# A change to a kernel

A Trainium2 kernel in Tile. Each change is traced through the code before it is run; then its result is given, and at the end why.

## The inputs

From the reference program:

~~~python
D_MODEL = 1024
BATCH = 1
SEQ = 128
DEPTH = 2
DEC_BATCH = 1
DEC_SEQ = 512
PAST_LEN = 256
GRID_W = 64
HEAD_DIM = 64
MIX_WIDTH = D_MODEL
GROUP_W = MIX_WIDTH // 4
H_A = GROUP_W // HEAD_DIM
KV_A = 2
H_B = GROUP_W // HEAD_DIM
KV_B = 2
WINDOW = 128
ATT_BLOCK = 128
ROPE_BASE = 10000.0
W_C = GROUP_W
C_BLOCKS = 4
C_BLOCK_W = W_C // C_BLOCKS
CONV_W = 4
CONV_PAD_L = 2
LRU_C = 8.0
H_D = GROUP_W // HEAD_DIM
RET_CHUNK = 128
D_FF = 2816
N_MOD = 9
EPS = 1e-6
NEG_INF = -1e30
IN_SPLITS = (H_A * HEAD_DIM, KV_A * HEAD_DIM, KV_A * HEAD_DIM,
             H_B * HEAD_DIM, KV_B * HEAD_DIM, KV_B * HEAD_DIM,
             W_C, W_C,
             GROUP_W, GROUP_W, GROUP_W, GROUP_W)
IN_WIDTH = sum(IN_SPLITS)
kernel_name = 'hybrid_prefix_diffusion_step'
_first_inputs = setup_inputs
_narrow_inputs = setup_inputs
~~~

The reference program's inputs, by name, type and shape:

~~~text
x_prompt: float32 [1, 128, 1024]
x_sample: float32 [1, 512, 1024]
cache_a_k: float32 [1, 2, 256, 2, 64]
cache_a_v: float32 [1, 2, 256, 2, 64]
cache_b_k: float32 [1, 2, 256, 2, 64]
cache_b_v: float32 [1, 2, 256, 2, 64]
state_c: float32 [1, 2, 2, 256]
state_d: float32 [1, 2, 2, 4, 64, 64]
c: float32 [1, 1024]
c_ctx: float32 [1024]
norm1_g: float32 [2, 1024]
norm2_g: float32 [2, 1024]
norm3_g: float32 [2, 1024]
w_mod: float32 [2, 1024, 9216]
b_mod: float32 [2, 9216]
ffn1_wg: float32 [2, 1024, 2816]
ffn1_wu: float32 [2, 1024, 2816]
ffn1_wd: float32 [2, 2816, 1024]
ffn2_wg: float32 [2, 1024, 2816]
ffn2_wu: float32 [2, 1024, 2816]
ffn2_wd: float32 [2, 2816, 1024]
w_in: float32 [2, 1024, 2560]
w_out: float32 [2, 1024, 1024]
a_qn: float32 [2, 64]
a_kn: float32 [2, 64]
a_sink: float32 [2, 4]
b_qn: float32 [2, 64]
b_kn: float32 [2, 64]
c_conv_w: float32 [2, 4, 256]
c_conv_b: float32 [2, 256]
c_wa: float32 [2, 2, 4, 64, 64]
c_ba: float32 [2, 2, 256]
c_wx: float32 [2, 2, 4, 64, 64]
c_bx: float32 [2, 2, 256]
c_lambda: float32 [2, 2, 256]
d_theta: float32 [2, 2, 4]
d_norm_g: float32 [2, 256]
~~~

## The kernel

This version passes the check below. Parts that the changes do not touch are left out, as marked.

~~~python
import concourse.bass as bass
import concourse.tile as tile
from concourse import mybir
F32 = mybir.dt.float32
F32R = mybir.dt.float32r
BF = mybir.dt.bfloat16
AF = mybir.ActivationFunctionType
OP = mybir.AluOpType
AX = mybir.AxisListType.X
L = 2
T = 640
CTX = 128
KC = 8
FF = 22
PARTS = ((0, 4), (4, 8), (8, 12), (12, 16), (16, 19), (19, 22))
PLAIN = ((5, 4), (4, 3))
ONPOOL = (1, 1)
SUMS = (2, 1)
CONSTS = 4
NMOD = ((48, 40), (40, 0))
AHEAD = 2
DEEP = 7
TICKS = (3.0, 0.3, 0.8, 1.0)
HALF = ((320, 640), (0, 320))
EPS = 1e-6
SLOT = 648
NSLOT = 41
NTHIN = 14
NALT = 5
NWIDE = 15
NLAST = (6, 3)
LEAD = 1
APART = (0, 6, 7)
SUM_AT = 50
BC_AT = 80
SUM1 = 1
BC1 = 4
ORDER = (
    "CaCCCCvLvrLarvvvLLLbsLvpLrprbrssrqsrsrLsptrsLpppqLp|!sputpLsptcqpcmccpMmqMmmcqtMmMmmqmMMmmqMqMcmcqMm"
    "MuqmmqqccMMMmmmucMmMnnnuNcNNnnNnMNnnMNNmMncNncnnNNcnnNnNmnNNNMnNnNNnMccnMNNN",) * L
def segs(a, b):
    out = []
    if a < CTX:
        out.append((a, min(b, CTX), 1))
    if b > CTX:
        out.append((max(a, CTX), b, 0))
    return out
def trunk(tc, A, O):
    nc = tc.nc
    V, S, G, PE, D = nc.vector, nc.scalar, nc.gpsimd, nc.tensor, nc.sync
    from contextlib import ExitStack, nullcontext
    with ExitStack() as es:
        cp = es.enter_context(tc.tile_pool(name="const", bufs=1))
        lp = es.enter_context(tc.tile_pool(name="layer", bufs=1))
        wp = es.enter_context(tc.tile_pool(name="work", bufs=NSLOT))
        pp = es.enter_context(tc.tile_pool(name="wide", bufs=NWIDE))
        sm = es.enter_context(tc.tile_pool(name="small", bufs=4))
        psum = {}
        def banks(two, one):
            if psum:
                psum["cm"].__exit__(None, None, None)
            psum["cm"] = tc.tile_pool(name="psum", bufs=1, space=bass.MemoryType.PSUM, reuse_waits="tile")
            psum.update(pool=psum["cm"].__enter__(), two=two, one=one)
        banks(3, 2)
        alt = {}
        def other():
            if alt:
                alt["cm"].__exit__(None, None, None)
            alt["cm"] = tc.tile_pool(name="alt", bufs=1, reuse_waits="tile")
            alt.update(pool=alt["cm"].__enter__(), n=0)
        def slot(name, dt=F32, w=SLOT):
            return wp.tile([128, w], dt, tag="w", name=name)
        def thin(name, w):
            return alt["pool"].tile([128, w], F32, tag="t", name=name, bufs=NTHIN)
        def tslot(name):
            alt["n"] += 1
            if alt["n"] > NALT:
                return slot(name, F32R, T)
            return alt["pool"].tile([128, T], F32R, tag="T", name=name, bufs=NALT)
        def wide(name, w=1024, dt=F32):
            return pp.tile([128, w], dt, tag="wide", name=name)
        def small(name, w, p=128):
            return sm.tile([p, w], F32, tag=name, name=name)
        def psS(name):
            return psum["pool"].tile([128, 1024], F32, tag="S", name=name, bufs=psum["two"])
        def psM(name):
            return psum["pool"].tile([128, 512], F32, tag="M", name=name, bufs=psum["one"])
        def load(name, w, src=None, dt=F32, pool=None, p=128):
            t = (pool or cp).tile([p, w], dt, name=name, tag=name)
            D.dma_start(out=t, in_=A[name] if src is None else src)
            return t
        def bcast(name, w, off=0, pool=None, tag=None):
            t = (pool or cp).tile([128, w], F32, name=tag or name, tag=tag or name)
            src = A[name]
            D.dma_start(out=t, in_=bass.AP(tensor=src.tensor, offset=src.offset + off, ap=[[0, 128], [1, w]]))
            return t
# ... lines 97 to 100 left out
        x = [cp.tile([128, T], F32, name=f"x{d}") for d in range(KC)]
# ... lines 102 to 107 left out
        ng32 = cp.tile([128, L * 24], F32, name="ng32")
        nb1 = cp.tile([128, KC], F32, name="nb1")
        ones = cp.tile([128, 1], F32, name="ones")
        V.memset(ones, 1.0)
        neghalf = cp.tile([128, 16], F32, name="neghalf")
# ... lines 113 to 117 left out
        tiles = {}
        fetched = {}
        def fetch(upto):
            while state["raw"] <= min(upto, len(raws) - 1):
                i = state["raw"]
                ap, n = raws[i]
                raw = wide("raw")
                dst = raw[:, :n]
                if len(ap.shape) == 3:
                    dst = dst.rearrange("p (a b) -> p a b", a=ap.shape[1])
                elif len(ap.shape) == 4:
                    dst = dst.rearrange("p (a b c) -> p a b c", a=ap.shape[1], b=ap.shape[2])
                D.dma_start(out=dst, in_=ap)
                tiles[i] = raw
                state["raw"] += 1
        def parts(src, n):
            if n <= 512:
                t = wide("wp", dt=F32R)
                hi, lo = t[:, :n], t[:, 512:512 + n]
            else:
                hi, lo = wide("whi", dt=F32R)[:, :n], wide("wlo", dt=F32R)[:, :n]
            def go():
                S.activation(hi, src, AF.Copy)
                V.tensor_sub(lo, src, hi.bitcast(F32))
            if state["hold"] is None:
                go()
            else:
                state["hold"].append(go)
            return hi, lo
        def take(ahead=2, deep=0):
            i = state["taken"]
            state["taken"] += 1
            while state["ready"] <= min(i + ahead, len(items) - 1):
                r, make = items[state["ready"]]
                fetch(r)
                fetched[state["ready"]] = make()
                state["ready"] += 1
            fetch(items[min(i + ahead + deep, len(items) - 1)][0])
            return fetched.pop(i)
        def plain(ap, n):
            raws.append((ap, n))
            r = len(raws) - 1
            items.append((r, lambda: parts(tiles.pop(r)[:, :n], n)))
        def halved(ap, n):
            raws.append((ap, 2 * n))
            r = len(raws) - 1
            items.append((r, lambda: parts(tiles[r][:, :n], n)))
            items.append((r, lambda: parts(tiles.pop(r)[:, n:2 * n], n)))
        def seven(gate, up):
            raws.append((gate, 1024))
            raws.append((up, 1024))
            r = len(raws) - 1
            st = {}
            def a11():
                st["g"] = tiles.pop(r - 1)
                return parts(st["g"][:, :512], 512)
            def s1():
                st["u"] = u = tiles.pop(r)
                st["s"] = wide("ws")
                V.tensor_add(st["s"][:, :512], u[:, :512], u[:, 512:])
                return parts(st["s"][:, :512], 512)
            def s2():
                V.tensor_sub(st["s"][:, 512:], st["s"][:, :512], st["g"][:, :512])
                return parts(st["s"][:, 512:], 512)
            def s4():
                st["s4"] = wide("ws")
                V.tensor_sub(st["s4"][:, :512], st["g"][:, 512:], st["s"][:, 512:])
                return parts(st["s4"][:, :512], 512)
            def s3():
                V.tensor_sub(st["s4"][:, 512:], st["g"][:, :512], st["u"][:, :512])
                return parts(st["s4"][:, 512:], 512)
            items.append((r - 1, a11))
            for make in (s1, s2, s4, s3, lambda: parts(st["g"][:, 512:], 512), lambda: parts(st["u"][:, 512:], 512)):
                items.append((r, make))
        def plan():
# ... lines 193 to 211 left out
        def ffn_units(l, w):
            for k0, k1 in PARTS:
                for f in range(k0, k1):
                    gu = [A["wgu"][l, w, f, i] for i in range(2)]
                    if f < PLAIN[l][w]:
                        for ap in gu:
                            plain(ap, 1024)
                    else:
                        seven(*gu)
                n = (k1 - k0) * 128
                for d in range(0, KC, 2):
                    halved(A["wd"][l, w, d:d + 2, :, k0 * 128:k1 * 128].rearrange("d p n -> p d n"), n)
        plan()
        def mm3(out, wh, wl, xh, xl, first, last, more=False):
            PE.matmul(out, wh, xh, start=first, stop=False, skip_group_check=more)
            PE.matmul(out, wh, xl, start=False, stop=False, skip_group_check=more)
            mark["pe"] = PE.matmul(out, wl, xh, start=False, stop=last, skip_group_check=more)
        def split(src, name, w=T):
            h = slot(name + "h", F32R, w)
            l = slot(name + "l", F32R, w)
            S.activation(h, src, AF.Copy)
            V.tensor_sub(l, src, h.bitcast(F32))
            return h, l
# ... lines 235 to 237 left out
        def mod_step(n=1):
            while n > 0 and modpos["i"] < len(modq):
                modq[modpos["i"]]()
                modpos["i"] += 1
                n -= 1
        def mod_until(key):
            while key not in modt:
                mod_step()
        cond = {}
        def load_cond():
            for c in range(2):
                t = wide("cond", 1024)
                src = A["cond"]
                D.dma_start(out=t, in_=bass.AP(tensor=src.tensor, offset=src.offset + c * 1024, ap=[[0, 128], [1, 1024]]))
                S.activation(t, t, AF.Silu)
                cond[c] = t
        def mod_row(l, g, k, c):
            if (l, g) not in modraw:
                modraw[(l, g)] = sm.tile([128, 2, KC], F32, tag="modraw", name="modraw", bufs=3)
            if c == 0:
                modraw["w"] = wide("wm")
                D.dma_start(out=modraw["w"], in_=A["wmod"][l, g * 8 + k])
            junk = slot("junk", BF, 1024)
            V.scalar_tensor_tensor(junk, modraw["w"], 1.0, cond[c], OP.mult, OP.mult,
                                   accum_out=modraw[(l, g)][:, c, k:k + 1])
        def mod_tick(l, g, k, c):
            def go():
                mod_row(l, g, k, c)
                if k == KC - 1 and c == 1:
                    mod_post(l, g, 0, KC)
            return go
        early = {}
        def after_start(n=""):
            st = ExitStack()
            for m in ("dma", "act" + n, "dve" + n):
                st.enter_context(tc.issue_after(mark[m].ins))
            return st
        def mod_load(k):
            early[k] = []
            for g in range(2):
                for i in range(2):
                    w = slot("wm", F32, 512)
                    mark["dma"] = D.dma_start(out=w, in_=A["wm0"][g * 8 + k, :, 512 * i:512 * i + 512])
                    early[k].append(w)
        def mod_first(k):
            p = psM("mod")
            for g in range(2):
                for i in range(2):
                    w = early[k][2 * g + i]
                    for q in range(4):
                        PE.matmul(p[32 * q:32 * q + 32, g * 128:g * 128 + 128], cs[:, 128 * i + 32 * q:128 * i + 32 * q + 32],
                                  w[:, q * 128:q * 128 + 128], start=i == 0, stop=i == 1)
            row = slot("mrow", F32, 256)
# ... lines 291 to 297 left out
        def mod_post(l, g, k0, k1, raw=None):
            if k0 == 0:
                modfin[(l, g)] = cp.tile([128, 2, KC], F32, name=f"mod{g}", tag=f"mod{g}", bufs=1)
# ... lines 301 to 328 left out
        def sumsq(d, a, b, apart):
            sq = nst.setdefault("sq", {})
            if d in apart and d not in sq:
                sq[d] = slot("sq", F32, T)
            if d in apart:
                S.activation(sq[d][:, a:b], x[d][:, a:b], AF.Square)
            else:
                t = slot("sqt", F32, T)
                S.activation(t[:, a:b], x[d][:, a:b], AF.Square)
                mark["sum"] = V.tensor_add(sq[0][:, a:b], sq[0][:, a:b], t[:, a:b])
# ... lines 339 to 352 left out
        def norm_bcast(half, p=None):
            r = nst[half]
            p = psM("nbc") if p is None else p
            for j in range(4):
                PE.transpose(p[:, 80 * j:80 * j + 80], r[:80, j:j + 1].to_broadcast([80, 128]), idn[:80, :80])
            nst[("b", half)] = p
        def norm_t(half, k, sc, t=None):
            a, b = HALF[half]
            p = nst[("b", half)]
            t = slot("nt", F32, T) if t is None else t
            for s0, s1, c in segs(a, b):
                V.scalar_tensor_tensor(t[:, s0:s1], x[k][:, s0:s1], sc[:, c, k:k + 1], p[:, s0 - a:s1 - a],
                                       OP.mult, OP.mult)
            return t
        def norm_h(half, k, h, t, sh, keep=False):
            a, b = HALF[half]
            if k not in h:
# ... lines 370 to 402 left out
        def quarters(h, q):
            for j, t4 in enumerate(q["t4"]):
                th, tl = h[j]
                S.activation(th[:, 320:], t4[:, 320:], AF.Copy)
                V.tensor_sub(tl[:, 320:], t4[:, 320:], th[:, 320:].bitcast(F32))
            one, two = slice(0, 320), slice(320, 640)
            cut = lambda t, c: (t[0][:, c], t[1][:, c])
            return {"11": [cut(h[j], one) for j in range(4)], "21": [cut(h[j + 4], one) for j in range(4)],
                    "22": [cut(h[j + 4], two) for j in range(4)], "t1": [cut(q["t12"][j], one) for j in range(4)],
                    "t2": [cut(q["t12"][j], two) for j in range(4)], "t4": [cut(h[j], two) for j in range(4)],
                    "t3": [cut(q["t3"][j // 2], (one, two)[j % 2]) for j in range(4)]}
        def gemm(out, unit, xs, a, b, off=0, nk=KC, ks=None, base=0):
            wh, wl = unit
            for k in range(nk) if ks is None else ks:
                w0 = off + k * 128
                xh, xl = xs[k]
                mm3(out[:, a - base:b - base], wh[:, w0:w0 + 128], wl[:, w0:w0 + 128], xh[:, a:b], xl[:, a:b], k == 0, k == nk - 1)
# ... lines 420 to 480 left out
        def ffn(l, w, nxt, nmod):
# ... lines 482 to 486 left out
            def tick(kind):
                acc[0] += TICKS[kind]
                if not cond or nmod == 0:
                    return
                if acc[1] is None:
                    acc[1] = acc[0] - TICKS[kind]
                    acc.append(modpos["i"])
                want = acc[2] + int(2 * nmod * min(1.0, (acc[0] - acc[1]) / (total - acc[1]) + 1e-9))
                mod_step(want - modpos["i"])
# ... lines 496 to 499 left out
            def strassen(q):
                X = psS("x")[:, :320]
                Y = psM("y")[:, :320]
                Z = psM("z")[:, :320]
# ... lines 504 to 533 left out
            for pi, (k0, k1) in enumerate(PARTS):
# ... lines 535 to 576 left out
                for _ in down(KC, 1, k1 - k0, hid, range(k0, k1), gate, end and nxt, n=NLAST[0]):
                    if not end:
                        tick(2)
        def down(nd, per, nk, xs, ks, gate, final=False, halves=False, n=0):
            def evac(d, pv, a, b, base=0):
                for s0, s1, c in segs(a, b):
                    V.scalar_tensor_tensor(x[d][:, s0:s1], pv[:, s0 - base:s1 - base], gate[:, c, d:d + 1], x[d][:, s0:s1],
                                           OP.mult, OP.add)
                if final:
                    sumsq(d, a, b, APART)
# ... lines 587 to 626 left out
        C = {}
        def mixer_consts():
# ... lines 629 to 631 left out
            idb = cp.tile([128, 128], BF, name="idb")
# ... lines 633 to 637 left out
            negsink = cp.tile([128, L * 4], F32, name="negsink")
            V.tensor_scalar(negsink, sink, -1.0, None, OP.mult)
            stc = cp.tile([128, L, 2, 2], F32, name="stc")
            temps = wide("temps")
            used = [0]
            def tiny(name, w):
                if name in ("lru_n", "lru_p", "lg", "nlg", "kdec", "dgain8"):
                    return cp.tile([128, w], F32, name=name)
                used[0] += w
                return temps[:, used[0] - w:used[0]]
            def atanh2(z, w, nm):
                z2 = tiny(nm + "z2", w)
                V.tensor_mul(z2, z, z)
                r = tiny(nm + "r", w)
                V.memset(r, 2.0 / 17.0)
                for k in range(7, -1, -1):
                    V.tensor_mul(r, r, z2)
                    V.tensor_scalar(r, r, 2.0 / (2 * k + 1), None, OP.add)
                V.tensor_mul(r, r, z)
                return r
# ... lines 658 to 721 left out
        def mixers(l):
            rcos, rsin, masks, idb, blk2, ccol, sink, negsink, stc, lru_n, lru_p, lg, nlg, kdec, dgain8 = [C[n] for n in "rcos rsin masks idb blk2 ccol sink negsink stc lru_n lru_p lg nlg kdec dgain8".split()]
            cc = ccol
            CW = lambda j, c: cc[:, l * 10 + c * 5 + j:l * 10 + c * 5 + j + 1]
            o1 = 10 * L
            BA = lambda d, c: cc[:, o1 + l * 4 + d * 2 + c:o1 + l * 4 + d * 2 + c + 1]
            o2 = 14 * L
            BX = lambda d, c: cc[:, o2 + l * 4 + d * 2 + c:o2 + l * 4 + d * 2 + c + 1]
# ... lines 730 to 732 left out
            DG = lambda c: dgain8[:, l * 2 + c:l * 2 + c + 1]
            SN = lambda d, c: lru_n[:, l * 4 + d * 2 + c:l * 4 + d * 2 + c + 1]
# ... lines 735 to 737 left out
            s0 = lp.tile([128, 2, 2, 64], F32, name="s0")
# ... lines 739 to 747 left out
            def tchunk(name):
                u = take()
                v = psS(name)[:, 192:832]
                for a, b in HALF:
                    gemm(v, u, h, a, b)
                return v
            ys = []
            def conv(v, c):
                xp = slot("xp")
                G.memset(xp[:, 0:2], 0.0)
                G.memset(xp[:, 130:133], 0.0)
                G.memset(xp[:, 645:646], 0.0)
                S.activation(xp[:, 2:130], v[:, 0:128], AF.Copy)
                S.activation(xp[:, 133:645], v[:, 128:640], AF.Copy)
                y = slot("y")
                V.tensor_scalar(y[:, :643], xp[:, 2:645], CW(2, c), CW(4, c), OP.mult, OP.add)
                for j in (0, 1, 3):
                    V.scalar_tensor_tensor(y[:, :643], xp[:, j:j + 643], CW(j, c), y[:, :643], OP.mult, OP.add)
                ys.append(y)
            conv(vcx, 0)
            act = {}
            def gates(c):
                y = ys[c]
                out = []
                for d in range(2):
                    for ax in range(2):
                        p = psS("gate")[:, 190:833]
                        wgt = wg[:, (d * 2 + ax) * 2 + c, :]
                        PE.matmul(p[:, 0:322], wgt, y[:, 0:322], start=True, stop=True)
                        PE.matmul(p[:, 322:643], wgt, y[:, 322:643], start=True, stop=True)
                        t = slot("ri")
                        act["sig"] = S.activation(t[:, :643], p, AF.Sigmoid, bias=BA(d, c) if ax == 0 else BX(d, c))
                        out.append(t)
                return out
            def gelu_in(v):
                x2 = slot("x2", F32, T)
                cy = slot("cy", F32, T)
                S.activation(x2, v, AF.Square)
                S.activation(cy, v, AF.Copy)
                V.tensor_scalar(x2, x2, 0.044715, 1.0, OP.mult, OP.add)
                G.tensor_mul(x2, x2, cy)
                return x2, cy
            cys, gts = [], []
            def branch():
                conv(tchunk("cx"), 1)
                yield
                for c in range(2):
                    cys.append(gelu_in(tchunk("cy")))
                    yield
                    gts.append(gates(c))
                    yield
            def behind(name):
                return tc.issue_after(act[name].ins) if name in act else nullcontext()
            def lru():
                hs = {}
# ... lines 803 to 825 left out
                for c in range(2):
                    for d in range(2):
                        r, i, a = hs[c, d]
                        G.tensor_mul(i[:, :643], i[:, :643], r[:, :643])
                        if d == 0:
                            V.tensor_tensor_scan(r[:, 0:128], a[:, 0:128], i[:, 0:128], 0.0, OP.mult, OP.add)
                            V.tensor_tensor_scan(r[:, 131:643], a[:, 131:643], i[:, 131:643], H0(d, c), OP.mult, OP.add)
                            V.tensor_copy(stc[:, l, 0, c:c + 1], r[:, 127:128])
                        else:
                            for s0_, s1_, ini in ((0, 128, 0.0), (131, 643, H0(d, c))):
                                V.tensor_tensor_scan(r[:, s0_:s1_][:, ::-1], a[:, s0_:s1_][:, ::-1],
# ... lines 837 to 844 left out
                    V.scalar_tensor_tensor(g[:, 128:640], g[:, 128:640], 0.5, rf[:, 131:643], OP.mult, OP.mult)
                    mixed[4 + c] = split(g, "mx")
                    yield
            qT, kT, qd, kc, dvn = {}, {}, {}, {}, {}
            def dproj(c):
# ... lines 850 to 854 left out
                for d in range(2):
                    t = slot("ed", F32, 512)
                    with behind("sqrt" if "sqrt" in act else "sig"):
                        act["tanh"] = S.activation(t, t1, AF.Exp, scale=lg[:, 12 * l + 8 + d * 2 + c:12 * l + 8 + d * 2 + c + 1])
                    e.append(t)
                qT[c] = split(v, "dq")
                V.tensor_mul(e[0], e[0], v[:, 128:640])
                t = slot("qdb", F32, 512)
# ... lines 863 to 866 left out
                kh, kl = slot("dkh", F32R, T), slot("dkl", F32R, T)
                S.activation(kh, v, AF.Copy, scale=0.125)
                V.scalar_tensor_tensor(kl, v, 0.125, kh.bitcast(F32), OP.mult, OP.subtract)
                kT[c] = (kh, kl)
                kc[c] = thin("kc", 128)
                S.activation(kc[c], v[:, 0:128], AF.Copy, scale=0.125)
                yield
            def dvalues():
                us = [take(2), take(1)]
                for c in range(2):
                    dvn[c] = slot("dvn", F32, T)
                yield
                for b in range(5):
                    p = nat_block(us, b, 4, 256)
                    for c in range(2):
                        S.activation(dvn[c][:, b * 128:b * 128 + 128], p[:, c * 128:c * 128 + 128], AF.Copy)
                    yield
            def nat_block(us, b, kper, n):
                p = psM("nat")
                for k in range(KC):
                    wh, wl = us[k // kper]
                    w0 = (k % kper) * n
                    hh, hl = h[k]
                    t0 = b * 128
                    PE.matmul(p[:, :n], hh[:, t0:t0 + 128], wh[:, w0:w0 + n], start=k == 0, stop=False)
                    PE.matmul(p[:, :n], hl[:, t0:t0 + 128], wh[:, w0:w0 + n], start=False, stop=False)
                    PE.matmul(p[:, :n], hh[:, t0:t0 + 128], wl[:, w0:w0 + n], start=False, stop=k == KC - 1)
                return p
            def retention(c):
                tts = []
                rel = wide("rel", 896)
                D.dma_start(out=rel, in_=A["rel"])
                for hh in range(2):
                    hd = 2 * c + hh
                    t = wide("tt", 896)
                    lf = lg[:, 12 * l + hd:12 * l + hd + 1]
                    nb = nlg[:, 12 * l + 4 + hd:12 * l + 4 + hd + 1]
# ... lines 904 to 912 left out
                for d in range(2):
                    for hh in range(2):
                        r0 = hh * 64
                        PE.matmul(o[r0:r0 + 64, :], s0[r0:r0 + 64, d, c, :], qd[c][d][r0:r0 + 64, :],
                                  start=d == 0, stop=False)
                kh, kl = kT[c]
                qh, ql = qT[c]
                def scores(j):
                    p = psS("rs")
                    for hh in range(2):
                        r0 = slice(hh * 64, hh * 64 + 64)
                        ks = slice(128 + j * 128, 256 + j * 128)
                        mm3(p[:, hh * 512:hh * 512 + 512], kh[r0, ks], kl[r0, ks], qh[r0, 128:640], ql[r0, 128:640],
                            True, True)
                    pm = []
                    for hh in range(2):
                        t = slot("pm", F32, 512)
                        V.tensor_mul(t, p[:, hh * 512:hh * 512 + 512], tts[hh][:, 384 - 128 * j:896 - 128 * j])
                        pm.append(t)
                    return pm
                def pv(j, pm):
                    for hh in range(2):
                        PE.matmul(o[hh * 64:hh * 64 + 64, :], dv(j + 1)[:, hh * 64:hh * 64 + 64],
                                  pm[hh], start=False, stop=j == 3)
                pm = scores(0)
                yield
# ... lines 939 to 944 left out
                for hh in range(2):
                    r0 = slice(hh * 64, hh * 64 + 64)
                    mm3(p[:, hh * 512:hh * 512 + 128], kh[r0, 0:128], kl[r0, 0:128], qh[r0, 0:128], ql[r0, 0:128],
                        True, True)
                pmc = thin("pmc", 256)
                for hh in range(2):
                    V.tensor_mul(pmc[:, hh * 128:hh * 128 + 128], p[:, hh * 512:hh * 512 + 128], tts[hh][:, 384:512])
                pv(3, pm)
                ob = slot("ro", F32, T)
                S.activation(ob[:, 128:640], o, AF.Copy)
                yield
                oc = psM("roc")
                for hh in range(2):
                    PE.matmul(oc[hh * 64:hh * 64 + 64, :128], dv(0)[:, hh * 64:hh * 64 + 64],
                              pmc[:, hh * 128:hh * 128 + 128], start=True, stop=True)
                S.activation(ob[:, 0:128], oc[:, :128], AF.Copy)
                sq = slot("rsq", F32, T)
                S.activation(sq, ob, AF.Square)
                pk = psM("kt")
                PE.transpose(pk[:, :128], kc[c], idn)
                kd = thin("kd", 256)
                for d in range(2):
                    for hh in range(2):
                        V.tensor_scalar(kd[:, (d * 2 + hh) * 64:(d * 2 + hh) * 64 + 64], pk[:, hh * 64:hh * 64 + 64],
                                        kdec[:, 8 * l + d * 4 + 2 * c + hh:8 * l + d * 4 + 2 * c + hh + 1], None, OP.mult)
                yield
                pst = psM("st")
                for d in range(2):
                    for hh in range(2):
                        i = d * 2 + hh
                        PE.matmul(pst[:64, i * 64:i * 64 + 64], kd[:, i * 64:i * 64 + 64],
                                  dv(0)[:, hh * 64:hh * 64 + 64], start=True, stop=True)
                so = thin("so", 256)
                S.activation(so[:64], pst[:64, :256], AF.Copy)
                D.dma_start(out=O["std"][l, c], in_=so[:64])
                pn = psM("rn")
                for b in range(5):
                    PE.matmul(pn[:, 2 * b:2 * b + 2], sq[:, b * 128:b * 128 + 128], blk2, start=True, stop=True)
                ss = small("rss", 10)
                V.tensor_scalar(ss, pn[:, :10], 64.0 * EPS, None, OP.add)
                rr = small("rrr", 10)
                G.tensor_tensor(rr, ss, neghalf[:, :10], op=OP.pow)
                yield
                pb = psS("rb")
                for b in range(5):
                    for hh in range(2):
                        PE.matmul(pb[hh * 64:hh * 64 + 64, b * 128:b * 128 + 128],
                                  rr[:, 2 * b + hh:2 * b + hh + 1].to_broadcast([128, 64]), idn, start=True, stop=True)
                V.scalar_tensor_tensor(ob, ob, DG(c), pb[:, :640], OP.mult, OP.mult)
                G.tensor_mul(ob, ob, sg[c])
                mixed[6 + c] = split(ob, "mx")
                yield
            att = {}
            def qkv(m):
                gain = slot("gain", F32, 384)
                gsrc = A["gain"]
                D.dma_start(out=gain, in_=bass.AP(tensor=gsrc.tensor, offset=gsrc.offset + l * 768 + m * 384,
                                                  ap=[[0, 128], [1, 384]]))
                V.tensor_scalar(gain, gain, 8.0, None, OP.mult)
                vn = slot("vn", F32, T)
                qk = [slot("qkh", F32R, T) for _ in range(3)], [slot("qkl", F32R, T) for _ in range(3)]
                att[m] = (qk, vn)
                ready = trs.setdefault(m, [])
                def tr(tiles, blocks, chunks):
                    for i_, c in enumerate(chunks):
                        p = psM("tr")
                        t0, n = blocks[0] * 128, len(blocks) * 128
                        for i, b in enumerate(blocks):
                            PE.transpose(p[:, i * 128:i * 128 + 128], tiles[b][:, i_ * 128:i_ * 128 + 128], idn)
                        S.activation(qk[0][c][:, t0:t0 + n], p[:, :n], AF.Copy)
                        V.tensor_sub(qk[1][c][:, t0:t0 + n], p[:, :n], qk[0][c][:, t0:t0 + n].bitcast(F32))
                for pas in range(2):
                    nh, chunks, g0 = ((2, (2,), 256), (4, (0, 1), 0))[pas]
                    nw = nh * 64
                    us = [take(2), take(1)]
                    yield
                    tiles = {}
                    for b in range(5):
                        p = nat_block(us, b, 4, 256)
                        sq = thin("qsq", 256)
                        q = thin("q", 256)
                        S.activation(q[:, :nw], p[:, :nw], AF.Copy)
                        S.activation(sq[:, :nw], p[:, :nw], AF.Square)
                        if pas == 0:
                            S.activation(vn[:, b * 128:b * 128 + 128], p[:, 128:256], AF.Copy)
                        ss = small("qss", 4)
                        V.tensor_reduce(ss[:, :nh], sq[:, :nw].rearrange("p (h d) -> p h d", h=nh), AX, OP.add)
                        V.tensor_scalar(ss[:, :nh], ss[:, :nh], 64.0 * EPS, None, OP.add)
                        rr = small("qrr", 4)
                        G.tensor_tensor(rr[:, :nh], ss[:, :nh], neghalf[:, :nh], op=OP.pow)
                        q3 = q[:, :nw].rearrange("p (h d) -> p h d", h=nh)
                        V.tensor_mul(q3, q3,
                                     rr[:, :nh].unsqueeze(2).to_broadcast([128, nh, 64]))
                        G.tensor_mul(q[:, :nw], q[:, :nw], gain[:, g0:g0 + nw])
                        if b == 0:
                            if pas == 0:
                                D.dma_start(out=O["kv"][l, 2 * m], in_=q[:, 0:128])
                                D.dma_start(out=O["kv"][l, 2 * m + 1], in_=vn[:, 0:128])
                        else:
                            n = b - 1
                            r = thin("r", 256)
                            r4 = r[:, :nw].rearrange("p (h a d) -> p h a d", h=nh, a=4)
                            q4 = q[:, :nw].rearrange("p (h a d) -> p h a d", h=nh, a=4)
                            sn = rsin[:, n * 64:n * 64 + 64].rearrange("p (a d) -> p a d", a=4)
                            for a in range(2):
                                V.tensor_mul(r4[:, :, a::2, :], q4[:, :, 1 - a::2, :],
                                             sn[:, None, a::2, :].to_broadcast([128, nh, 2, 16]))
                            cs = rcos[:, None, n * 64:n * 64 + 64].to_broadcast([128, nh, 64])
                            G.tensor_mul(q3, q3, cs)
                            V.tensor_add(q[:, :nw], q[:, :nw], r[:, :nw])
                        tiles[b] = q
                        if b == 0:
                            ready.append(lambda t=tiles, c=chunks: tr(t, (0,), c))
                        if b == 4:
                            ready.append(lambda t=tiles, c=chunks: tr(t, (1, 2, 3, 4), c))
                        yield
            trs = {}
            def qktr(m):
                for i in range(4):
                    trs[m][i]()
                    yield
            cache = {}
            def load_cache():
                ck = slot("ck", F32, 512)
                D.dma_start(out=ck, in_=A["ck"][l])
                cv = slot("cv", F32, 512)
                D.dma_start(out=cv, in_=A["cv"][l])
                cache["k"], cache["v"] = split(ck, "ck", 512), cv
            def attention(m):
                (qkh, qkl), vn = att[m]
                (ckh, ckl), cv = cache["k"], cache["v"]
                for g in range(2):
                    if (2 * m + g) not in mixed:
                        mixed[2 * m + g] = (slot("mxh", F32R, T), slot("mxl", F32R, T))
                items = []
                for b in range(5):
                    for g in range(2):
                        for kv in range(2):
                            items.append((b, g, kv))
                def scores(b, g, kv):
                    r = slice(kv * 64, kv * 64 + 64)
                    qh, ql = qkh[g][r, b * 128:b * 128 + 128], qkl[g][r, b * 128:b * 128 + 128]
                    p = psS("sc")
                    if b == 0:
                        mm3(p[:, 512:640], qh, ql, qkh[2][r, 0:128], qkl[2][r, 0:128], True, True)
                        lo, hi = 512, 640
                        vs = [vn[:, 0:128]]
                    else:
                        n = b - 1
                        mm3(p[:, 256:512], qh, ql, ckh[r, m * 256:m * 256 + 256], ckl[r, m * 256:m * 256 + 256], True, True)
                        n0, n1 = (max(0, n - 1), min(4, n + 2)) if m == 0 else (0, 4)
                        w = (n1 - n0) * 128
                        k0 = 128 + n0 * 128
                        band = [(n - 1, 0), (n + 1, 1)] if m == 0 else []
                        band = [(j, i) for j, i in band if n0 <= j < n1]
                        mm3(p[:, 512:512 + w], qh, ql, qkh[2][r, k0:k0 + w], qkl[2][r, k0:k0 + w], True, not band)
                        for e, (j, i) in enumerate(band):
                            c0 = 512 + (j - n0) * 128
                            PE.matmul(p[:, c0:c0 + 128], idb, masks[:, i * 128:i * 128 + 128], start=False,
                                      stop=e == len(band) - 1)
                        lo, hi = 256, 512 + w
                        vs = [cv[:, m * 256 + i * 128:m * 256 + i * 128 + 128] for i in range(2)]
                        vs += [vn[:, 128 + j * 128:256 + j * 128] for j in range(n0, n1)]
                    w = hi - lo
                    mx = small("mx", 1)
                    V.tensor_reduce(mx, p[:, lo:hi], AX, OP.max)
                    nm = small("nm", 1)
                    if m == 0:
                        si = l * 4 + g * 2 + kv
                        V.tensor_scalar(nm, mx, -0.125, negsink[:, si:si + 1], OP.mult, OP.min)
                    else:
                        V.tensor_scalar(nm, mx, -0.125, None, OP.mult)
                    P = wide("P", 768)
                    sums = small("sum", 1)
                    S.activation(P[:, :w], p[:, lo:hi], AF.Exp, bias=nm, scale=0.125, accum_out=sums)
                    if m == 0:
                        es_ = small("esink", 1)
                        S.activation(es_, sink[:, si:si + 1], AF.Exp, bias=nm)
                        V.tensor_add(sums, sums, es_)
                    rc = small("rc", 1)
                    V.reciprocal(rc, sums)
                    V.tensor_scalar(P[:, :w], P[:, :w], rc, None, OP.mult)
                    return P, w, vs
                def trans(P, w):
                    t = wide("PT", 768)
                    h = (w // 128 + 1) // 2 * 128
                    for a0, a1 in ((0, h), (h, w)):
                        if a1 > a0:
                            p = psM("pt")
                            for c0 in range(a0, a1, 128):
                                PE.transpose(p[:, c0 - a0:c0 - a0 + 128], P[:, c0:c0 + 128], idn)
                            S.activation(t[:, a0:a1], p[:, :a1 - a0], AF.Copy)
                    return t
                def pv(b, g, pts, vs):
                    o = psM("ao")
                    nb = len(vs)
                    for i in range(nb):
                        for kv in range(2):
                            PE.matmul(o[kv * 64:kv * 64 + 64, :128], vs[i][:, kv * 64:kv * 64 + 64],
                                      pts[kv][:, i * 128:i * 128 + 128], start=i == 0, stop=i == nb - 1)
                    mh, ml = mixed[2 * m + g]
                    t0 = b * 128
                    S.activation(mh[:, t0:t0 + 128], o[:, :128], AF.Copy)
                    V.tensor_sub(ml[:, t0:t0 + 128], o[:, :128], mh[:, t0:t0 + 128].bitcast(F32))
                q = []
                def ahead():
                    for it in items:
                        q.append(scores(*it))
                        yield
                def behind():
                    pts = {}
                    ready = None
                    for b, g, kv in items:
                        P, w, vs = q.pop(0)
                        pts[kv] = trans(P, w)
                        if ready:
                            pv(*ready)
                            ready = None
                        if kv == 1:
                            ready = (b, g, (pts[0], pts[1]), vs)
                            pts = {}
# ... lines 1166 to 1170 left out
            def att_step(m, i):
                if m not in attm:
                    attm[m] = attention(m)
                yield from attm[m][i]
            mod_until((l, 5))
            g2 = modt[(l, 5)]
            streams = {"C": branch(), "L": lru(), "a": dproj(0), "b": dproj(1), "v": dvalues(),
                       "r": retention(0), "s": retention(1), "p": qkv(0), "q": qkv(1), "t": qktr(0), "u": qktr(1),
                       "m": att_step(0, 0), "M": att_step(0, 1), "n": att_step(1, 0), "N": att_step(1, 1),
                       "c": down(KC, 2, 4, mixed, (4, 5, 6, 7), g2, halves=True)}
            for t in ORDER[l]:
                if t == "!":
                    load_cache()
                elif t == "|":
                    banks(2, 4)
                else:
                    next(streams[t])
            for g in streams.values():
                assert next(g, None) is None
            banks(3, 2)
            for _ in down(KC, 2, 4, mixed, (0, 1, 2, 3), g2, True, n=NLAST[1]):
                pass
        mod_load(0)
# ... lines 1194 to 1202 left out
        for half in range(2):
            norm_bcast(half)
            a, b = HALF[half]
            S.activation(nb[:, a:b], nst[("b", half)][:, :b - a], AF.Copy)
            nst[("b", half)] = nb[:, a:b]
        for l in range(L):
            ffn(l, 0, True, NMOD[l][0])
            mod_until((l, 4))
            mod_until((l, 3))
# ... lines 1212 to 1217 left out
        D.dma_start(out=O["stc"], in_=C["stc"])
        alt["cm"].__exit__(None, None, None)
        psum["cm"].__exit__(None, None, None)
def _layout(inp):
# ... lines 1222 to 1234 left out
    def cols(w):
        l, k, n = w.shape
        return w.reshape(l, 8, 128, n // 128, 128).transpose(0, 3, 2, 1, 4).reshape(l, n // 128, 128, 1024)
# ... lines 1238 to 1244 left out
    def dn(w):
        return w.reshape(L, 22, 128, 8, 128).transpose(0, 3, 2, 1, 4).reshape(L, 8, 128, 22 * 128)
# ... lines 1247 to 1253 left out
    def nat(cols_, kper):
        m = w[:, :, cols_]
        n = m.shape[-1]
        return m.reshape(L, 8 // kper, kper, 128, n).transpose(0, 1, 3, 2, 4).reshape(L, 8 // kper, 128, kper * n)
# ... lines 1258 to 1263 left out
    wo = wo[:, rows].reshape(L, 8, 128, 8, 128)
    for nm, ks, per in (("wocd", (4, 5, 6, 7), 2), ("woab", (0, 1, 2, 3), 2)):
        v = wo[:, list(ks)].reshape(L, len(ks), 128, 8 // per, per, 128)
        a[nm] = asc(v.transpose(0, 3, 2, 4, 1, 5).reshape(L, 8 // per, 128, 1024))
    half = 32
    inv = (1.0 / (np.float32(10000.0) ** (np.arange(0, half, 2, dtype=f) / f(half)))).astype(f)
    row = np.repeat(np.arange(8), 64).astype(f)
    col = np.tile(np.arange(64), 8).astype(f)
    cs, sn = np.zeros((512, 64), f), np.zeros((512, 64), f)
    for i, pos in enumerate((row, col)):
        ang = (pos[:, None] * inv[None, :]).astype(f)
        c_, s_ = np.cos(ang).astype(f), np.sin(ang).astype(f)
# ... lines 1276 to 1290 left out
    def pc(v):
        return v.reshape(-1, 128).T
# ... lines 1293 to 1302 left out
        cl.append(np.repeat(th[l].reshape(4, 2), 64, axis=1).T)
    a["theta"] = asc(np.concatenate(cl, 1))
    wg = np.zeros((L, 128, 2, 2, 2, 128), f)
    for i, nm in enumerate(("c_wa", "c_wx")):
        v = g[nm].reshape(L, 2, 2, 2, 64, 64)
        for b in range(2):
# ... lines 1309 to 1312 left out
    a["gain"] = asc(np.stack([np.concatenate([np.tile(g[p + "_qn"], (1, 4)), np.tile(g[p + "_kn"], (1, 2))], 1)
                              for p in "ab"], 1).reshape(-1))
    a["ck"] = asc(np.stack([g[n][0].reshape(L, 256, 128).transpose(0, 2, 1) for n in ("cache_a_k", "cache_b_k")], 2)
                  .reshape(L, 128, 512))
    a["cv"] = asc(np.stack([g[n][0].reshape(L, 2, 128, 128).transpose(0, 2, 1, 3) for n in ("cache_a_v", "cache_b_v")], 2)
                  .reshape(L, 128, 512))
    return a
_OUTS = {"y": (8, 128, 640), "kv": (L, 4, 128, 128), "stc": (128, L, 2, 2), "std": (L, 2, 64, 256)}
def kernel(**inputs):
# ... lines 1322 to 1324 left out
    arrays = {"in_" + k: v for k, v in _layout(inputs).items()}
    nc = _bacc.Bacc("TRN2", target_bir_lowering=False, num_devices=1)
    A = {k[3:]: nc.dram_tensor(k, v.shape, mybir.dt.from_np(v.dtype), kind="ExternalInput").ap()
         for k, v in arrays.items()}
    O = {k: nc.dram_tensor("out_" + k, s, F32, kind="ExternalOutput").ap() for k, s in _OUTS.items()}
# ... lines 1330 to 1332 left out
    y = r["out_y"].reshape(1024, 640).T
    kv = r["out_kv"]
    cache = [np.ascontiguousarray(kv[:, i].reshape(1, L, 128, 2, 64)) for i in range(4)]
    stc = np.ascontiguousarray(r["out_stc"].transpose(1, 2, 3, 0).reshape(1, L, 2, 256))
    std = r["out_std"].reshape(L, 2, 64, 2, 2, 64).transpose(0, 3, 1, 4, 2, 5)
    std = np.ascontiguousarray(std.reshape(1, L, 2, 4, 64, 64))
    return (np.ascontiguousarray(y[:128])[None], np.ascontiguousarray(y[128:])[None], cache[0], cache[1],
            cache[2], cache[3], stc, std)
~~~

## The check

Each version is built for the chip and then run in the instruction-level simulator with its race detector on. The run must end, and the outputs must be finite and agree with the reference within bounds. A version can fail by a data race, a semaphore race, a deadlock, NaN or inf, wrong values, a read of memory that it has not written, or a refusal by the build. The simulator fills memory that was never written with NaN and refuses most reads of bytes that still belong to an earlier tile. Tile gives a tile its slot at its first write; tiles of one tag take their slots in the order in which the code first writes them, while other ready work may be reordered; a deadlock over slots is found when the kernel is built.

## Change 1, to the kernel above

~~~diff
--- before.py
+++ after.py
@@ -22,6 +22,7 @@
 DEEP = 7
 TICKS = (3.0, 0.3, 0.8, 1.0)
 HALF = ((320, 640), (0, 320))
+ROWS = (slice(0, 64), slice(64, 128))
 EPS = 1e-6
 SLOT = 648
 NSLOT = 41
@@ -1002,17 +1003,26 @@
                                                   ap=[[0, 128], [1, 384]]))
                 V.tensor_scalar(gain, gain, 8.0, None, OP.mult)
                 vn = slot("vn", F32, T)
-                qk = [slot("qkh", F32R, T) for _ in range(3)], [slot("qkl", F32R, T) for _ in range(3)]
-                att[m] = (qk, vn)
+                qs = [[slot("q2", F32R, T) for _ in ROWS] for _ in range(2)]
+                ks = [(slot("kkh", F32R, T), slot("kkl", F32R, T)) for _ in ROWS]
+                att[m] = (qs, ks, vn)
                 ready = trs.setdefault(m, [])
                 def tr(tiles, blocks, chunks):
-                    for i_, c in enumerate(chunks):
+                    t0, n = blocks[0] * 128, len(blocks) * 128
+                    c = slice(t0, t0 + n)
+                    for i_ in range(2):
                         p = psM("tr")
-                        t0, n = blocks[0] * 128, len(blocks) * 128
                         for i, b in enumerate(blocks):
                             PE.transpose(p[:, i * 128:i * 128 + 128], tiles[b][:, i_ * 128:i_ * 128 + 128], idn)
-                        S.activation(qk[0][c][:, t0:t0 + n], p[:, :n], AF.Copy)
-                        V.tensor_sub(qk[1][c][:, t0:t0 + n], p[:, :n], qk[0][c][:, t0:t0 + n].bitcast(F32))
+                        if len(chunks) == 1:
+                            hi, lo = ks[i_]
+                            S.activation(hi[:, c], p[:, :n], AF.Copy)
+                            V.tensor_sub(lo[:, c], p[:, :n], hi[:, c].bitcast(F32))
+                        else:
+                            for kv in range(2):
+                                t, r, o = qs[i_][kv], ROWS[kv], ROWS[1 - kv]
+                                S.activation(t[r, c], p[r, :n], AF.Copy)
+                                V.tensor_sub(t[o, c], p[r, :n], t[r, c].bitcast(F32))
                 for pas in range(2):
                     nh, chunks, g0 = ((2, (2,), 256), (4, (0, 1), 0))[pas]
                     nw = nh * 64
@@ -1051,7 +1061,18 @@
                                              sn[:, None, a::2, :].to_broadcast([128, nh, 2, 16]))
                             cs = rcos[:, None, n * 64:n * 64 + 64].to_broadcast([128, nh, 64])
                             G.tensor_mul(q3, q3, cs)
-                            V.tensor_add(q[:, :nw], q[:, :nw], r[:, :nw])
+                            if pas == 1:
+                                V.tensor_add(q, q, r)
+                        if pas == 0:
+                            twice = thin("qq", 256)
+                            q4, r4 = (t[:, :128].rearrange("p (h d) -> p h d", h=2)[:, :, None, :].to_broadcast([128, 2, 2, 64])
+                                      for t in (q, q if b == 0 else r))
+                            out = twice.rearrange("p (h c d) -> p h c d", h=2, c=2)
+                            if b == 0:
+                                S.activation(out, q4, AF.Copy)
+                            else:
+                                V.tensor_add(out, q4, r4)
+                            q = twice
                         tiles[b] = q
                         if b == 0:
                             ready.append(lambda t=tiles, c=chunks: tr(t, (0,), c))
@@ -1065,14 +1086,18 @@
                     yield
             cache = {}
             def load_cache():
-                ck = slot("ck", F32, 512)
-                D.dma_start(out=ck, in_=A["ck"][l])
+                cache["k"] = []
+                for kv in range(2):
+                    ck = slot("ck", F32, 512)
+                    for r in ROWS:
+                        D.dma_start(out=ck[r], in_=A["ck"][l][ROWS[kv]])
+                    cache["k"].append(split(ck, "ck", 512))
                 cv = slot("cv", F32, 512)
                 D.dma_start(out=cv, in_=A["cv"][l])
-                cache["k"], cache["v"] = split(ck, "ck", 512), cv
+                cache["v"] = cv
             def attention(m):
-                (qkh, qkl), vn = att[m]
-                (ckh, ckl), cv = cache["k"], cache["v"]
+                qs, ks, vn = att[m]
+                cv = cache["v"]
                 for g in range(2):
                     if (2 * m + g) not in mixed:
                         mixed[2 * m + g] = (slot("mxh", F32R, T), slot("mxl", F32R, T))
@@ -1082,22 +1107,24 @@
                         for kv in range(2):
                             items.append((b, g, kv))
                 def scores(b, g, kv):
-                    r = slice(kv * 64, kv * 64 + 64)
-                    qh, ql = qkh[g][r, b * 128:b * 128 + 128], qkl[g][r, b * 128:b * 128 + 128]
+                    q2 = qs[g][kv][:, b * 128:b * 128 + 128]
+                    def mm2(out, keys, c, last=True):
+                        PE.matmul(out, q2, keys[0][:, c], start=True, stop=False)
+                        PE.matmul(out, q2, keys[1][:, c], start=False, stop=last)
                     p = psS("sc")
                     if b == 0:
-                        mm3(p[:, 512:640], qh, ql, qkh[2][r, 0:128], qkl[2][r, 0:128], True, True)
+                        mm2(p[:, 512:640], ks[kv], slice(0, 128))
                         lo, hi = 512, 640
                         vs = [vn[:, 0:128]]
                     else:
                         n = b - 1
-                        mm3(p[:, 256:512], qh, ql, ckh[r, m * 256:m * 256 + 256], ckl[r, m * 256:m * 256 + 256], True, True)
+                        mm2(p[:, 256:512], cache["k"][kv], slice(m * 256, m * 256 + 256))
                         n0, n1 = (max(0, n - 1), min(4, n + 2)) if m == 0 else (0, 4)
                         w = (n1 - n0) * 128
                         k0 = 128 + n0 * 128
                         band = [(n - 1, 0), (n + 1, 1)] if m == 0 else []
                         band = [(j, i) for j, i in band if n0 <= j < n1]
-                        mm3(p[:, 512:512 + w], qh, ql, qkh[2][r, k0:k0 + w], qkl[2][r, k0:k0 + w], True, not band)
+                        mm2(p[:, 512:512 + w], ks[kv], slice(k0, k0 + w), not band)
                         for e, (j, i) in enumerate(band):
                             c0 = 512 + (j - n0) * 128
                             PE.matmul(p[:, c0:c0 + 128], idb, masks[:, i * 128:i * 128 + 128], start=False,
~~~

### Trace

1. The hunks, in order.
- `ROWS`: two 64-partition slices.
- `qkv` tiles: `qk` (3 hi + 3 lo slots of tag "w") becomes `qs` (2x2 slots) and `ks` (2 pairs). `tr` now makes two transposes per pass into PSUM tag "M".
- `qkv` pass 0: a new thin tile `qq` (tag "t", 14 bufs). The final add is moved.
- `load_cache`: two `ck` loads, each split into hi and lo (tag "w"), plus `cv`.
- `attention`: unpacks the new tuple.
- `scores`: `mm2` with 128 contraction rows replaces `mm3` with 64.

2. Is the arithmetic of `mm2` the same product? `S.activation(t[r, c], p[r, :n], AF.Copy)` puts the hi half of head kv in rows `ROWS[kv]`, and `V.tensor_sub(t[o, c], ...)` puts the lo half in the other 64 rows. Both halves of `ks[kv]` must then hold key head kv. In pass 0, `twice` viewed as (h c d) with h=2, c=2, d=64 has columns 0:128 = head 0 twice and 128:256 = head 1 twice. Transposing columns `i_*128` gives head `i_` in both row halves of `ks[i_]`. The two matmuls sum (qh+ql)kh + (qh+ql)kl, which is the former three terms plus ql·kl, so the product agrees.

3. Are query heads still mapped properly? In pass 1 `nw` is 256, and `i_` = 0, 1 gives chunk g, whose rows 0-63 and 64-127 are the former `qkh[g][r]` with r = kv*64. `qs[i_][kv]` matches `qs[g][kv]`. All 128 rows of columns 0:128 come from the b=0 transposes and 128:640 from the b=1..4 ones, so no unwritten bytes are read.

4. Does `V.tensor_sub(t[o, c], p[r, :n], t[r, c].bitcast(F32))` break an operand rule? It has one PSUM input and one SBUF input, both starting at partition 0 or both at 64; the output starts at the other. The Trainium skill's VectorE page limits an instruction to care about two SBUF inputs in different quadrants; here there is only one SBUF input. An output quadrant different from that of the last Vector output into the same memory makes an instruction held, which is only a wait. Reads of `t[r]` and writes of `t[o]` are disjoint.

5. Pass 0, b=0: the generator's tuple is `(q, q if b == 0 else r)`, so `r` is untouched when it does not exist. `S.activation(out, q4, AF.Copy)` fills all 256 columns of `twice`. At b=3: `G.tensor_mul(q3, q3, cs)` and the two `r4` multiplies come first, then the add of `q4` and `r4` over [128, 2, 2, 64]. The cache output DMA of `q[:, 0:128]` precedes `q = twice`, so it still reads the old tile. These bytes are sound.

6. Cache: `ck[r]` for both r receives `A["ck"][l][ROWS[kv]]`, 64 rows of 512, so every row is written before `split(ck, "ck", 512)`. `cache["k"][kv]` is a pair, used as `keys[0]` and `keys[1]`. Shapes agree.

7. PSUM in `scores`: `p[:, 256:512]` lies in the first bank and `p[:, 512:512 + w]` in the second. Each group starts once, and the band matmuls keep `start=False` after `not band` = False. Unchanged grouping. "tr" takes two M tiles in turn, each read at once; no hold.

8. Thin tag, 14 slots. A block has `q`, `sq`, `r` passing and one held tile, `qq` or `q`. Around the fifth "q", pass-1 tiles of m=0 for blocks 1-4 (4) wait for the fourth "t", and m=1 holds blocks 1-3 (3); with three or four transients that is about 11. No cycle appears here.

9. Tag "w": `NSLOT = 41` is unchanged. How many are live? Slots are taken at first write and freed after the last reader. Growth: per m, 7 (6 + `vn`) becomes 9 (4 + 4 + `vn`); the cache holds 3 before and 5 after.

10. Walk ORDER[0] after "|": `!sputpLsptcqpcmccpMmqMmmcqtMmMmmqmMM`. "!" fills the cache. The first "u" runs `trs[1][0]`, writing `ks` of m=1: formerly 2 slots (`qkh[2]`, `qkl[2]`), now 4, and they live until attention(1). The third "t" fills all four `qs` of m=0. `mixed[4..7]` are 8 slots read by "c"; "c" occurs 16 times up to nearly the end of the string, so they stay. `gain` of m=0 is finished at the twelfth "p", but `gain` of m=1 is needed until the twelfth "q".

11. Count at the time the pv calls of (b=0, g=0) and (b=0, g=1) have written `mixed[0]` and `mixed[1]`, near the fifth "M", with "q" only at 5 or 6 of 12. Excluding `h`, before the change: mixed 8 + 4, att0 7, att1 `vn` + `gain` + 2 = 4, cache 3, total 26. After: 12 + 9 + 6 + 5 = 32. That leaves 9 slots for `h`.

12. How much of `h` is in tag "w"? `nat_block` reads `hh, hl = h[k]` for k in 0..7, 16 tiles of 640 columns, and "q" still needs all of them. `norm_h` is left out, so their pool is not printed. With `slot` it is 16; with `tslot` at most `NALT` = 5 go elsewhere, leaving 11. Sixteen would make the old total 42, over 41, so at least one tile differs from this count. The old version therefore shows only that `h` takes 15 or fewer by this tally.

13. Could `h` take 9 or fewer? The other room is small: 41 x 2592 = 106272 B, 15 wide x 4096 = 61440 B, `x` 8 x 2560 = 20480 B and 14 thin x 1024 = 14336 B make 202528 B, against about 208 KiB = 212992 B usable by the Trainium skill's SBUF page. A separate home for seven or more 2560 B tiles, 17920 B, does not fit beside these. Even with 11, the new total is 32 + 11 = 43 > 41.

14. What happens when the 42nd is due? The first write of a later `mixed` slot, made by "M", must wait for a free slot. The live ones are released by later items: `h` by later "q" steps, `ks` by later scores, `mixed[4..7]` by later "c". Later "q" steps allocate no "w" slot, so could they run ahead and free `h`? Their nat blocks use psM and thin tiles; thin first writes are ordered in code order, and PSUM tag "M" is shared with `o = psM("ao")` and the tiles behind it. The `o` of the blocked pv cannot be released until its copy to `mh` runs. Work behind that first writes a later "w" tile therefore waits on the blocked write, which likely closes a cycle.

15. Weighing. Values, operands and unwritten reads close by the lines in steps 2-7. The remaining fault is six more long-lived "w" slots (2 per mixer half and 2 for the cache) under an unchanged `NSLOT = 41` and unchanged `ORDER`, in a pool whose old total was near its count. The one unseen point is where `norm_h` puts `h`. The forecast is a slot deadlock found at the build.

Verdict before the run: it deadlocks (chance of passing: 17 in 100).

### Result

The version deadlocked.

~~~text
DeadlockException: Deadlock detected!
Tile mxl_7021 (needed by I-7023, InstTensorTensor from kernel.py::234) is waiting for a slot of tag 'w' of pool 'work' (bufs=41); all of that tag's slots are held by ckh_6869, ckh_6876, ckl_6870, ckl_6877, cv_6880, gain_6282, gain_6494, hh_5335, hh_5341, hh_5347, hh_5353, hh_5359, hh_5365, hh_5371, hh_5375, hl_5336, hl_5342, hl_5348, hl_5354, hl_5360, hl_5366, hl_5372, hl_5376, kkh_6290, kkh_6292, kkh_6502, kkh_6504, kkl_6291, kkl_6293, kkl_6503, kkl_6505, mxh_6573, mxh_6655, mxh_7003, mxh_7020, mxl_6574, mxl_6656, mxl_7004, ro_6589, vn_6285, vn_6497.
Tile dn_7222 (needed by I-7223, InstMatmult from kernel.py::227) is waiting for a slot of tag 'M' of pool 'psum' (bufs=4); all of that tag's slots are held by dn_7089, dn_7187, tr_7065, tr_7071.
If the tiles on a line above must be live at the same time, raise bufs= for their tag or give some of them another tag.
  line 1357, in kernel: with tile.TileContext(nc) as tc:
~~~

## Trying a fix

Steps 9 and 15 found this: no room for the extra long-lived "w" tiles. The message's 41 holders of 'w' are sixteen hh/hl, eight kkh/kkl, five ckh/ckl/cv, seven mxh/mxl, two gain, two vn and ro_6589; mxl_7021 from `split` needs a 42nd, earlier than step 14's attention write.

~~~diff
--- before.py
+++ after.py
@@ -998,13 +998,17 @@
             att = {}
             def qkv(m):
-                gain = slot("gain", F32, 384)
+                gain = slot("gain", F32, T)
                 gsrc = A["gain"]
-                D.dma_start(out=gain, in_=bass.AP(tensor=gsrc.tensor, offset=gsrc.offset + l * 768 + m * 384,
+                D.dma_start(out=gain[:, :384], in_=bass.AP(tensor=gsrc.tensor, offset=gsrc.offset + l * 768 + m * 384,
                                                   ap=[[0, 128], [1, 384]]))
-                V.tensor_scalar(gain, gain, 8.0, None, OP.mult)
+                V.tensor_scalar(gain[:, :384], gain[:, :384], 8.0, None, OP.mult)
+                if m == 1:
+                    D.dma_start(out=gain[:, 384:640], in_=A["cv"][l][:, 0:256])
+                    cache["v"] = gain[:, 384:640]
                 vn = slot("vn", F32, T)
                 qs = [[slot("q2", F32R, T) for _ in ROWS] for _ in range(2)]
-                ks = [(slot("kkh", F32R, T), slot("kkl", F32R, T)) for _ in ROWS]
-                att[m] = (qs, ks, vn)
+                ks = [slot("kkh", F32R, T) for _ in ROWS]
+                kl = slot("kkl", F32R, T)
+                att[m] = (qs, ks, kl, vn)
                 ready = trs.setdefault(m, [])
                 def tr(tiles, blocks, chunks):
@@ -1016,7 +1020,7 @@
                             PE.transpose(p[:, i * 128:i * 128 + 128], tiles[b][:, i_ * 128:i_ * 128 + 128], idn)
                         if len(chunks) == 1:
-                            hi, lo = ks[i_]
+                            hi, r = ks[i_], ROWS[i_]
                             S.activation(hi[:, c], p[:, :n], AF.Copy)
-                            V.tensor_sub(lo[:, c], p[:, :n], hi[:, c].bitcast(F32))
+                            V.tensor_sub(kl[r, c], p[r, :n], hi[r, c].bitcast(F32))
                         else:
                             for kv in range(2):
@@ -1086,17 +1090,26 @@
                     yield
             cache = {}
-            def load_cache():
-                cache["k"] = []
+            def load_cache(m=0):
+                mc = slice(m * 256, m * 256 + 256)
+                ck = slot("ck", F32, 512)
                 for kv in range(2):
-                    ck = slot("ck", F32, 512)
                     for r in ROWS:
-                        D.dma_start(out=ck[r], in_=A["ck"][l][ROWS[kv]])
-                    cache["k"].append(split(ck, "ck", 512))
-                cv = slot("cv", F32, 512)
-                D.dma_start(out=cv, in_=A["cv"][l])
-                cache["v"] = cv
+                        D.dma_start(out=ck[r, kv * 256:kv * 256 + 256], in_=A["ck"][l][ROWS[kv], mc])
+                ckh = slot("ckh", F32R, 512)
+                ckl = slot("ckl", F32R, 256)
+                S.activation(ckh, ck, AF.Copy)
+                for kv in range(2):
+                    r, kc_ = ROWS[kv], slice(kv * 256, kv * 256 + 256)
+                    V.tensor_sub(ckl[r, :], ck[r, kc_], ckh[r, kc_].bitcast(F32))
+                cache["k"] = (ckh, ckl)
+                if m == 1:
+                    cv = slot("cv", F32, 256)
+                    D.dma_start(out=cv, in_=A["cv"][l][:, mc])
+                    cache["v"] = cv
             def attention(m):
-                qs, ks, vn = att[m]
-                cv = cache["v"]
+                qs, ks, kl, vn = att[m]
+                if m == 1:
+                    load_cache(1)
+                (ckh, ckl), cv = cache["k"], cache["v"]
                 for g in range(2):
                     if (2 * m + g) not in mixed:
@@ -1109,15 +1122,17 @@
                 def scores(b, g, kv):
                     q2 = qs[g][kv][:, b * 128:b * 128 + 128]
-                    def mm2(out, keys, c, last=True):
-                        PE.matmul(out, q2, keys[0][:, c], start=True, stop=False)
-                        PE.matmul(out, q2, keys[1][:, c], start=False, stop=last)
+                    r = ROWS[kv]
+                    qh = qs[g][kv][r, b * 128:b * 128 + 128]
+                    def mm2(out, hi, lo, last=True):
+                        PE.matmul(out, q2, hi, start=True, stop=False)
+                        PE.matmul(out, qh, lo, start=False, stop=last)
                     p = psS("sc")
                     if b == 0:
-                        mm2(p[:, 512:640], ks[kv], slice(0, 128))
+                        mm2(p[:, 512:640], ks[kv][:, 0:128], kl[r, 0:128])
                         lo, hi = 512, 640
                         vs = [vn[:, 0:128]]
                     else:
                         n = b - 1
-                        mm2(p[:, 256:512], cache["k"][kv], slice(m * 256, m * 256 + 256))
+                        mm2(p[:, 256:512], ckh[:, kv * 256:kv * 256 + 256], ckl[r, :])
                         n0, n1 = (max(0, n - 1), min(4, n + 2)) if m == 0 else (0, 4)
                         w = (n1 - n0) * 128
@@ -1125,5 +1140,5 @@
                         band = [(n - 1, 0), (n + 1, 1)] if m == 0 else []
                         band = [(j, i) for j, i in band if n0 <= j < n1]
-                        mm2(p[:, 512:512 + w], ks[kv], slice(k0, k0 + w), not band)
+                        mm2(p[:, 512:512 + w], ks[kv][:, k0:k0 + w], kl[r, k0:k0 + w], not band)
                         for e, (j, i) in enumerate(band):
                             c0 = 512 + (j - n0) * 128
@@ -1131,5 +1146,5 @@
                                       stop=e == len(band) - 1)
                         lo, hi = 256, 512 + w
-                        vs = [cv[:, m * 256 + i * 128:m * 256 + i * 128 + 128] for i in range(2)]
+                        vs = [cv[:, i * 128:i * 128 + 128] for i in range(2)]
                         vs += [vn[:, 128 + j * 128:256 + j * 128] for j in range(n0, n1)]
                     w = hi - lo
~~~

At the reported point 42 wanted tiles become 37: one kkl per mixer, two cache tiles, cached values beside the second gain. Two matmuls still give the three original products. While h lives the later total is 43 against an old 42, so mixed[1] must wait for the last "q". Only the (0,1) and (1,1) outputs should then hold banks of 'M', likely leaving two. That wait is the main risk. Chance of passing: 66 in 100.

The patched version passed the check.

The run confirms that the patched version builds and that its outputs agree; it was not run on a chip. The patch cures the fault by shortening the list of live "w" tiles. It shows neither the 43-tile tally nor the wait forecast for mixed[1], which rest partly on left-out lines of `behind`. Given up are the ql·kl product of the change and the early load of mixer 1's cache, now issued in `attention(1)`.

## Why change 1 failed

The deciding rule is in the text under "The check" and in the message: one tag's tiles are first written in code order, and a first write waits while every slot of the tag is held. Before the change, the same point had two key tiles fewer for each mixer and two cache tiles fewer, so 35 slots were held. `NSLOT` and `ORDER` did not change.

Tag 'M' likely closes the cycle. Two of its banks hold `dn` tiles, which likely need mixed[7]. The other two hold `tr` tiles, whose copies likely need `q2` slots that come after the blocked tile in the order of tag "w". Later `nat_block` tiles then get no bank, so `h` is not freed.

On a chip. The build stops while the instructions are being ordered, so no program exists and nothing reaches a chip.

The trace in hindsight. Steps 9 and 15 decided it: six more long-lived "w" slots under 41. The place was wrong.
- Step 7, "each read at once; no hold": false; two `tr` tiles are among the four holders of tag 'M'.
- Step 11, "That leaves 9 slots for `h`": the tally is for the fifth "M"; at the actual stall the holders other than `h` are 25, with no `q2` among them.
- Step 12, "`h` takes 15 or fewer": the message lists 16. A tally of 42 in the passing kernel does not rule that out, since a first write may wait for a slot without closing a cycle.
- Step 14, "The first write of a later `mixed` slot, made by "M"": the writer is `split`. No `ao` tile holds an 'M' slot.

Steps 12 and 13 rested on left-out lines.

To carry over. When a change adds long-lived tiles to a shared tag without changing its slot count, tally the live tiles at each first write in the emitted order, not only at the expected peak, and check which second tag's tiles keep the releasing work waiting.
